# A change to a kernel

A Trainium2 kernel in raw Bass. Each change is traced through the code before it is run; then its result is given, and at the end why.

## The inputs

From the reference program:

~~~python
D_MODEL = 1024
BATCH = 1
SEQ = 256
DEPTH = 1
RET_HEADS = 4
RET_QK_DIM = 128
RET_V_DIM = 256
RET_CHUNK = 128
RET_QK_W = RET_HEADS * RET_QK_DIM
RET_V_W = RET_HEADS * RET_V_DIM
NA_HEADS = 8
NA_HEAD_DIM = 64
NA_W = NA_HEADS * NA_HEAD_DIM
GRID_W = 64
NA_WIN_ROWS = 8
NA_WIN_COLS = 16
NA_Q_BLOCK_COLS = 16
NA_K_BLOCK_COLS = 32
NA_REL_ROWS = 2 * NA_WIN_ROWS - 1
NA_REL_COLS = 2 * NA_WIN_COLS - 1
D_FF = 2816
RMS_EPS = 1e-6
ROPE_BASE = 10000.0
NEG_INF = -1e30
MIX_SPLITS = (RET_QK_W, RET_QK_W, RET_V_W, RET_V_W, NA_W, NA_W, NA_W, D_MODEL, D_MODEL)
MIX_IN_W = sum(MIX_SPLITS)
DEPTH_2 = 2
N_MIXERS = 2
N_A = (DEPTH_2 + 1) // 2
N_B = DEPTH_2 // 2
WIDTH = 3 * D_MODEL // 2
LRU_HEADS = 12
LRU_BLOCK = WIDTH // LRU_HEADS
CONV_A = 4
CONV_B = 3
LRU_C = 8.0
NORM_EPS = 1e-6
_drawn_inputs = setup_inputs
def setup_inputs(seed=0):
    out = dict(first_inputs(seed))
    for name, value in second_inputs(seed + 1).items():
        if name != "x":
            out[name + "_2"] = value
    return out
def setup_inputs(seed=0):
    import zlib
    import numpy as np
    out = dict(_drawn_inputs(seed))
    spreads = {}
    factors = {'na_rel_bias': 8.0,
     'ffn2_post_norm': 3.031,
     'norm_g_2': 3.491,
     'a_conv_b_2': 3.123,
     'a_gate_b_2': 8.0,
     'final_g_2': 2.836}
    for name, (base, spread) in spreads.items():
        noise = np.random.default_rng([zlib.crc32(name.encode()), seed]).standard_normal(out[name].shape)
        drawn = base * np.exp(spread * noise) if base else spread * noise
        out[name] = __import__('jax').numpy.asarray(drawn.astype(out[name].dtype))
    for name, factor in factors.items():
        out[name] = (out[name] * factor).astype(out[name].dtype)
    return out
~~~

## The kernel

This version passes the check below. Parts that the changes do not touch are left out, as marked.

~~~python
from contextlib import ExitStack
import numpy as np
import concourse.bass as bass
from concourse import mybir
F32 = mybir.dt.float32
F32R = mybir.dt.float32r
ALU = mybir.AluOpType
ACT = mybir.ActivationFunctionType
P = 128
S = 256
T = S // P
DM = 1024
KD = DM // P
FF = 2816
W2 = 1536
CH = W2 // P
RH, RQ, RV = 4, 128, 256
NH, ND = 8, 64
GW, GR = 64, S // 64
WIN = 16
REL_R, REL_C = 15, 31
EPS = 1e-6
BIG = 1e30
UNIT = 512
GROUP = 4 * UNIT
RING = 6
STAGES = [("f1_in", 22), ("f1_out", 11), ("mix_in", 26), ("na_out", 2), ("ret_out", 4), ("mix_out", 4),
          ("f2_in", 22), ("f2_out", 11), ("a_in", 12), ("a_out", 6), ("b_in", 24), ("b_out", 6)]
NG = sum(n for _, n in STAGES)
FIRST_GROUP = {name: sum(n for _, n in STAGES[:i]) for i, (name, _) in enumerate(STAGES)}
GROUPS = dict(STAGES)
ACC_READERS = {"f1_in": "V" * 11, "f1_out": "V", "mix_in": "AAAVVAAVVAAAA", "na_out": "V", "mix_out": "V",
               "f2_in": "V" * 11, "f2_out": "V", "a_in": "AA", "a_out": "V", "b_in": "V" * 12, "b_out": "V"}
ACC_ORDER = "".join(ACC_READERS.values())
FIRST_ACC = {}
for _name in ACC_READERS:
    FIRST_ACC[_name] = sum(len(v) for k, v in ACC_READERS.items() if k in FIRST_ACC)
FILL_COUNTS = [("t0", 4), ("f1_in", 11), ("t1", 4), ("nq", 2), ("nk", 2), ("rq", 2), ("rk", 2), ("rs", 4), ("rp", 4),
               ("yna", 2), ("yret", 4), ("merged", 4), ("t2", 4), ("f2_in", 11), ("t3", 4),
               ("a_in", 4), ("t4", 4), ("b_in", 12)]
FIRST_FILL = {name: sum(n for _, n in FILL_COUNTS[:i]) for i, (name, _) in enumerate(FILL_COUNTS)}
SPLIT_COUNTS = [("t0", 4), ("f1_in", 11), ("t1", 4), ("yna", 2), ("yret", 4), ("merged", 4), ("t2", 4),
                ("f2_in", 11), ("t3", 4), ("gate", 6), ("t4", 4), ("b_in", 12)]
FIRST_SPLIT = {name: sum(n for _, n in SPLIT_COUNTS[:i]) for i, (name, _) in enumerate(SPLIT_COUNTS)}
A_STRAIGHT, A_PAIRS = 4, 8
RELEASE = []
# ... lines 47 to 57 left out
NORMS = [(0, False, 0.0, None), (1, True, 0.5, "f1_out"), (2, True, 1.0, "mix_out"), (3, True, 0.5, "f2_out"),
         (4, False, 1.0, "a_out"), (5, False, 1.0, "b_out")]
NEXT_GROUP = [FIRST_GROUP[name] for name in ("f1_in", "mix_in", "f2_in", "a_in", "b_in")] + [NG]
class Chain:
    def __init__(self, engine, semaphore):
        self.engine, self.semaphore, self.base, self.n = engine, semaphore, 0, 0
    def __call__(self, instruction):
        instruction.then_inc(self.semaphore, 1)
        self.n += 1
        self.engine.wait_ge(self.semaphore, self.base + self.n)
def build(nc, weights, x_in, gains, ident_in, rot_in, colmask_in, dist_in, decay_in, lam_in, bias_in, gate_w_in,
          gate_b_in, conv_a_in, conv_ab_in, conv_b_in, out):
    with ExitStack() as ctx:
        base = nc.sbuf_base + (-nc.sbuf_base) % 32
        cursor = [base]
        def at(name, shape, dt, offset):
            return nc.alloc_sbuf_tensor_at(name, shape, dt, offset=offset)
        def sb(name, shape, dt=F32):
            size = 4 * int(np.prod(shape[1:]))
            size += -size % 32
            tensor = at(name, shape, dt, cursor[0])
            cursor[0] += size
            return tensor
        def sem(name):
            return ctx.enter_context(nc.semaphore(name))
        w_lo = at("w_lo", [P, RING, GROUP], F32R, cursor[0])
        raw = sb("raw", [P, RING, GROUP])
        w_hi = sb("w_hi", [P, RING, GROUP], F32R)
        xT_hi = sb("xT_hi", [P, KD, S], F32R)
        xT_lo = sb("xT_lo", [P, KD, S], F32R)
# ... lines 88 to 114 left out
        area = cursor[0] + (base - cursor[0]) % 1024
        temp_at = nc.sbuf_usable_end - 4 * T * DM - 64
        temp_at = temp_at() if callable(temp_at) else temp_at
        temp_at -= temp_at % 32
        assert temp_at - area >= 67584, temp_at - area
        tmp = at("tmp", [P, T, DM], F32, temp_at)
        hT_hi = at("hT_hi", [P, FF // P, S], F32R, area)
        hT_lo = at("hT_lo", [P, FF // P, S], F32R, area + 22528)
# ... lines 123 to 128 left out
        yretT_lo = at("yretT_lo", [P, KD, S], F32R, area + 8192)
        rqT = at("rqT", [P, RH, S], F32, area + 16384)
        rkT = at("rkT", [P, RH, S], F32, area + 20480)
        m_ret = at("m_ret", [P, T, DM], F32, area + 16384)
        rv = at("rv", [P, T, RH * RV], F32, area + 24576)
        ynaT_hi = at("ynaT_hi", [P, NH // 2, S], F32R, area + 24576)
        ynaT_lo = at("ynaT_lo", [P, NH // 2, S], F32R, area + 28672)
        decay = at("decay", [P, RH, T, S], F32, area + 32768)
        m_na = at("m_na", [P, T, DM], F32, area + 32768)
        y_ret = at("y_ret", [P, T, RH * RV], F32, area + 40960)
        y_na = at("y_na", [P, T, NH * ND], F32, area + 49152)
        stage = at("stage", [P, T, 512], F32, area + 53248)
        rot_b = at("rot_b", [P, T, 512], F32, area + 57344)
        dist = at("dist", [P, 2, T, S], F32, temp_at + 4096)
        bias_raw = at("bias_raw", [P, 2, GR, GW], F32, area + 61440)
        bias_m = at("bias_m", [P, 2, GR, GW], F32, area + 63488)
        neg_s = at("neg_s", [P, 2, S], F32, area + 65536)
        prob = at("prob", [P, 2, S], F32, temp_at)
        probT = at("probT", [P, 2, T, P], F32, temp_at + 2048)
        u = at("u", [P, CH, S], F32, area)
        ri = at("ri", [P, CH, 2, S], F32, area + 12288)
        av = at("av", [P, CH, S], F32, area + 36864)
        gate_w = at("gate_w", [P, CH, 2, P], F32, area + 51200)
        a_stage = [at("a_stage0", [P, T, 512], F32, area + 63488), at("a_stage1", [P, T, 512], F32, temp_at)]
        yg = at("yg", [P, 4, 512], F32, temp_at)
        yT_hi = at("yT_hi", [P, CH, S], F32R, area + 51200)
        yT_lo = at("yT_lo", [P, CH, S], F32R, area + 12288)
        b_gate = at("b_gate", [P, T, 256], F32, area)
        b_prod = at("b_prod", [P, 2, T, 256], F32, area + 2048)
        b_conv = at("b_conv", [P, S], F32, area + 6144)
        b_y = at("b_y", [P, 2, S], F32, area + 7168)
        acc = ctx.enter_context(nc.psum_tensor("acc", [P, T, 2, UNIT], F32))
        aux = ctx.enter_context(nc.psum_tensor("aux", [P, 4, UNIT], F32))
        landed = [sem(f"landed{i}") for i in range(RING)]
        half_landed, half_hi, half_lo = sem("half_landed"), sem("half_hi"), sem("half_lo")
        hi_done = sem("hi_done")
        lo_done = sem("lo_done")
        group_used = sem("group_used")
        acc_full = [sem(f"acc_full{t}") for t in range(T)]
        acc_free_act = [sem(f"acc_free_act{t}") for t in range(T)]
        acc_free_dve = [sem(f"acc_free_dve{t}") for t in range(T)]
        gate_ready = [sem(f"gate_ready{t}") for t in range(T)]
        bank_full = sem("bank_full")
        bank_hi = sem("bank_hi")
        bank_free = sem("bank_free")
        consts_in = sem("consts_in")
        x_landed = [sem(f"x_landed{t}") for t in range(T)]
        ident_landed = sem("ident_landed")
        gain0_landed = sem("gain0_landed")
# ... lines 178 to 215 left out
        pair_taken = sem("pair_taken")
        gate_tanh_ready = sem("gate_tanh_ready")
        q_ready = sem("q_ready")
        y_low = sem("y_low")
        mult_ready = sem("mult_ready")
        yg_ready = sem("yg_ready")
        b_y_ready = sem("b_y_ready")
        stored = sem("stored")
        def wait_acc_free(pe, t, n):
            a = ACC_ORDER[:n].count("A")
            v = n - a
            if a:
                pe.wait_ge(acc_free_act[t], a)
            if v:
                pe.wait_ge(acc_free_dve[t], v)
        def act_frees(t, instruction):
            instruction.then_inc(acc_free_act[t], 1)
        def pair_bank(b):
            return acc[:, b % 4 // 2, b % 2]
        block = ctx.enter_context(nc.Block())
        @block.sync
        def _(sp):
            sp.dma_start(x[:, 0, :], x_in[0:P, :]).then_inc(x_landed[0], 16)
            sp.dma_start(gain_pre[:], gains[0:1, :].partition_broadcast(P)).then_inc(gain0_landed, 16)
            for g in range(RING):
                if g == 0:
                    sp.dma_start(raw[:, 0, 0:GROUP // 2], weights[0][:, 0:GROUP // 2]).then_inc(half_landed, 16)
                    sp.dma_start(raw[:, 0, GROUP // 2:], weights[0][:, GROUP // 2:]).then_inc(landed[0], 16)
                else:
                    sp.dma_start(raw[:, g, :], weights[g]).then_inc(landed[g], 16)
                if g == 1:
                    sp.dma_start(x[:, 1, :], x_in[P:2 * P, :]).then_inc(x_landed[1], 16)
            for g in range(RING, NG):
                kind, n = RELEASE[g - RING]
                sp.wait_ge({"used": group_used, "acc": acc_full[1], "ret": ret_acc_full, "pair": pair_full}[kind], n)
                sp.dma_start(raw[:, g % RING, :], weights[g]).then_inc(landed[g % RING], 16)
            for t in range(T):
                for h in range(2):
# ... lines 254 to 258 left out
        def _(pool):
# ... lines 260 to 264 left out
            def load_gains(n, post, pre):
                if post is not None:
                    pool.dma_start(gain_post[:], gains[post:post + 1, :].partition_broadcast(P)).then_inc(gains_in, 16)
                pool.dma_start(gain_pre[:], gains[pre:pre + 1, :].partition_broadcast(P)).then_inc(gains_in, 16)
# ... lines 269 to 275 left out
            def load_bias(s):
                t, h = s // NH, s % NH
                if s >= 2:
                    pool.wait_ge(bias_ready, s - 1)
                for r in range(2):
                    first = GR - 1 - 2 * t - r
                    pool.dma_start(bias_raw[r * GW:(r + 1) * GW, s % 2], bias_in[:, h, first:first + GR, :])\
                        .then_inc(bias_in_s[s % 2], 16)
# ... lines 284 to 293 left out
            def mask_bias(s):
                pool.wait_ge(bias_in_s[s % 2], 32 * (s // 2 + 1))
                if s == 0:
                    pool.wait_ge(consts_in, 16 * 8)
                if s >= 2:
                    pool.wait_ge(s_reduced, s - 1)
                g.tensor_tensor(bias_m[:, s % 2], bias_raw[:, s % 2],
                                colmask[:].unsqueeze(1).to_broadcast([P, GR, GW]), ALU.add).then_inc(bias_ready, 1)
                if s + 2 < T * NH:
                    load_bias(s + 2)
            mask_bias(0)
            mask_bias(1)
            for n in range(2 * T):
                t = n % T
                pool.wait_ge(acc_free_dve[t], ACC_ORDER[:FIRST_ACC["mix_in"] + 4 + n // T].count("V"))
                g.tensor_tensor(stage[:, t], stage[:, t], rot_b[:, t], ALU.add).then_inc(rot_done, 1)
                mask_bias(n + 2)
            for s in range(2 * T + 2, T * NH):
# ... lines 312 to 318 left out
            def input_gates(chunks):
                for ch in chunks:
                    pool.wait_ge(g_taken, ch + 1)
                    step(g.tensor_tensor(ri[:, ch, 1], ri[:, ch, 1], u[:, ch], ALU.mult))
                    g.tensor_tensor(ri[:, ch, 1], ri[:, ch, 1], u[:, ch], ALU.add).then_inc(iu_ready, 1)
            input_gates(range(CH))
            pool.wait_ge(xn_ready, 20)
            load_gains(5, None, 8)
        @block.scalar
        def _(act):
# ... lines 329 to 331 left out
            def round_group(g):
                act.wait_ge(landed[g % RING], 16 * (g // RING + 1))
                a.activation(w_hi[:, g % RING], raw[:, g % RING], ACT.Copy).then_inc(hi_done, 1)
            def round_to(n):
                while split[0] < min(n, NG):
                    round_group(split[0])
                    split[0] += 1
            def take_hi(stage_name, n, dst, bank, source=None, scale=1.0):
                act.wait_ge(bank_full, FIRST_FILL[stage_name] + n + 1)
                a.activation(dst, source if source is not None else aux[:, bank], ACT.Copy, scale=scale)\
                    .then_inc(bank_hi, 1)
            def norm(n, post, factor, stage_name):
                def root(t, which):
                    c = which * 2 + t
                    step(a.activation(tmp[:, t], acc[:, t] if which == 0 else x[:, t], ACT.Square,
                                      accum_out=sumsq[:, c:c + 1]))
                    a.activation(std[:, c:c + 1], sumsq[:, c:c + 1], ACT.Sqrt, bias=eps1[:], scale=1.0 / DM)\
                        .then_inc(post_std if which == 0 else pre_std, 1)
                def first(t):
                    if post:
                        act.wait_ge(acc_full[t], FIRST_ACC[stage_name] + 1)
                        root(t, 0)
                def second(t):
                    if post:
                        act.wait_ge(x_ready, 2 * (n - 1) + t + 1)
                    elif n:
                        act.wait_ge(acc_free_dve[t], ACC_ORDER[:FIRST_ACC[stage_name] + 1].count("V"))
                    else:
                        act.wait_ge(x_landed[t], 16)
                    root(t, 1)
                def parts(t):
                    if n == 5:
                        return
                    for h in range(2):
                        take_hi(f"t{n}", 2 * t + h, xT_hi[:, 4 * h:4 * h + 4, t * P:(t + 1) * P], 2 * t + h,
                                source=aux[:, 2 * t + h].rearrange("p (c q) -> p c q", c=4))
                after = NEXT_GROUP[n]
                if n == 0:
                    second(0)
                    parts(0)
                    act.wait_ge(half_landed, 16)
                    a.activation(w_hi[:, 0, 0:GROUP // 2], raw[:, 0, 0:GROUP // 2], ACT.Copy).then_inc(half_hi, 1)
                    act.wait_ge(landed[0], 16)
                    a.activation(w_hi[:, 0, GROUP // 2:], raw[:, 0, GROUP // 2:], ACT.Copy).then_inc(hi_done, 1)
                    split[0] = 1
                    round_to(2)
# ... lines 378 to 390 left out
            def load_sqrt():
                a.activation(spare[:], zero[:], ACT.Sqrt).then_inc(sqrt_loaded, 1)
                loads[0] += 1
                act.wait_ge(sqrt_loaded, loads[0])
# ... lines 395 to 401 left out
            def swiglu(which, normed):
# ... lines 403 to 405 left out
                def silu(j, par, t):
                    act.wait_ge(acc_full[t], c0 + 1 + j)
                    if not (isinstance(j, int) and j == 0 and prods0 == 0):
                        act.wait_ge(acc_free_dve[t], prods0 + j)
                    a.activation(silu_g[:, t], acc[:, t, par, 0:256], ACT.Silu).then_inc(gate_ready[t], 1)
                def hidden_hi(j, par):
                    act.wait_ge(bank_full, f0 + 1 + j)
                    dst = hT_hi[:, bass.ds(2 * j, 2), :] if not isinstance(j, int) else hT_hi[:, 2 * j:2 * j + 2, :]
                    a.activation(dst, aux[:, par].rearrange("p (c q) -> p c q", c=2), ACT.Copy).then_inc(bank_hi, 1)
                def column(j, par, rounds):
                    rounds()
                    silu(j, par, 0)
                    if not (isinstance(j, int) and j == 0):
                        hidden_hi(j - 1, 1 - par)
                    silu(j, par, 1)
# ... lines 421 to 444 left out
            def exp_step(s):
                act.wait_ge(s_reduced, s + 1)
                if s >= 2:
                    act.wait_ge(pT_full, s - 1)
                a.activation(prob[:, s % 2], neg_s[:, s % 2], ACT.Exp, bias=neg_max[:, s:s + 1], scale=-1.0,
                             accum_out=prob_sum[:, s:s + 1]).then_inc(p_ready, 1)
            def ret_squares(h):
                act.wait_ge(bank_full, FIRST_FILL["rp"] + h + 1)
                for t in range(T):
                    i = a.activation(rot_b[:, t, 0:RV], aux[:, 0, t * RV:(t + 1) * RV], ACT.Square,
                                     accum_out=ret_sumsq[:, t, h:h + 1])
                    if t == 0:
                        step(i)
                    else:
                        i.then_inc(ret_sq, 1)
                act.wait_ge(ret_sq, h + 1)
            for c in range(13):
                for t in range(T):
# ... lines 463 to 467 left out
                    if c < 2:
                        if c:
                            act.wait_ge(bank_full, FIRST_FILL["nq"] + t + 1)
                        i = a.activation(stage[:, t], source, ACT.Copy, scale=ND ** -0.5 if c == 0 else 1.0)
                        act_frees(t, i)
                    elif c == 2:
                        act_frees(t, a.activation(nv[:, t], source, ACT.Copy))
                    elif c in (5, 6):
                        act_frees(t, a.activation(rv[:, t, (c - 5) * 512:(c - 4) * 512], source, ACT.Copy))
                    elif c in (7, 8):
                        i = a.activation(y_ret[:, t, (c - 7) * 512:(c - 6) * 512], source, ACT.Tanh, scale=0.5)
                        i.then_inc(gate_ready[t], 1)
                    elif c >= 9:
                        dst, col = (m_ret, c - 9) if c < 11 else (m_na, c - 11)
                        act_frees(t, a.activation(dst[:, t, col * 512:(col + 1) * 512], source, ACT.Tanh, scale=0.5))
                    if 3 <= slot < 3 + RH:
                        h = slot - 3
# ... lines 485 to 490 left out
                    if slot == 22:
                        a.activation(ret_std[:], ret_sumsq[:], ACT.Sqrt, bias=eps4[:], scale=4.0 / RV)\
                            .then_inc(ret_std_s, 1)
                    if slot == 24:
# ... lines 495 to 504 left out
            for t in range(T):
                for h in range(2):
                    take_hi("merged", 2 * t + h, xT_hi[:, 4 * h:4 * h + 4, t * P:(t + 1) * P], 2 * t + h,
                            source=aux[:, 2 * t + h].rearrange("p (c q) -> p c q", c=4), scale=0.5)
                if t == 0:
                    round_to(FIRST_GROUP["mix_out"] + 4)
# ... lines 511 to 515 left out
            def conv_start(f):
                if f < A_STRAIGHT:
                    act.wait_ge(bank_full, f0 + f + 1)
                else:
                    act.wait_ge(pair_full, f - A_STRAIGHT + 1)
                source = aux[:, f % 2] if f < A_STRAIGHT else pair_bank(f - A_STRAIGHT)
                for k in range(2):
                    ch = 2 * f + k
                    a.activation(u[:, ch], source[:, k * S:(k + 1) * S], ACT.Identity,
                                 bias=conv_ab[:, ch:ch + 1], scale=conv_a[:, ch, 3:4]).then_inc(conv_head, 1)
            def gates_of(ch):
                act.wait_ge(g_full, ch + 1)
                for k in range(2):
                    i = a.activation(ri[:, ch, k], aux[:, 2 + ch % 2, k * S:(k + 1) * S],
                                     ACT.Tanh if k else ACT.Sigmoid, bias=gate_b[:, ch, k:k + 1],
                                     scale=0.5 if k else 1.0)
                    if k == 1:
                        i.then_inc(g_taken, 1)
            def exp_tanh(ch):
                act.wait_ge(g_taken, ch + 1)
                a.activation(av[:, ch], ri[:, ch, 0], ACT.Exp, scale=lrate[:, ch:ch + 1]).then_inc(et_ready, 1)
                a.activation(ri[:, ch, 0], ri[:, ch, 0], ACT.Tanh, scale=lrate_half[:, ch:ch + 1]).then_inc(et_ready, 1)
            def gated_hi(n):
                act.wait_ge(yg_ready, n + 1)
                a.activation(yT_hi[:, 2 * n:2 * n + 2, :], yg[:, n % 4].rearrange("p (c q) -> p c q", c=2), ACT.Copy)\
                    .then_inc(bank_hi, 1)
            def root(m):
                act.wait_ge(et_ready, 8 * (m + 1))
                a.activation(ri[:, 4 * m:4 * m + 4, 0], ri[:, 4 * m:4 * m + 4, 0], ACT.Sqrt,
                             bias=zero[:], scale=-1.0).then_inc(mult_ready, 1)
            def stage_columns(c, t):
                act.wait_ge(acc_full[t], c0 + c + 1)
                act_frees(t, a.activation(a_stage[c][:, t], acc[:, t, c], ACT.Copy))
            def gate_tanh(p):
                act.wait_ge(pair_full, p + 3)
                if p >= 4:
                    act.wait_ge(y_low, p - 3)
                a.activation(yg[:, p % 4], pair_bank(p + 2), ACT.Tanh, scale=0.5).then_inc(gate_tanh_ready, 1)
            a_out = FIRST_GROUP["a_out"]
            round_to(g0 + 4)
            stage_columns(0, 0)
            round_to(g0 + 5)
            stage_columns(1, 0)
            round_to(g0 + 6)
            stage_columns(0, 1)
            round_to(g0 + 7)
            stage_columns(1, 1)
            conv_start(0)
            conv_start(1)
            round_to(g0 + 8)
            conv_start(2)
            conv_start(3)
            conv_start(4)
            gates_of(0)
            gates_of(1)
            round_to(g0 + 9)
            gates_of(2)
            gates_of(3)
            round_to(g0 + 10)
            conv_start(5)
            gates_of(4)
            gates_of(5)
            round_to(g0 + 11)
            gates_of(6)
            gates_of(7)
            gate_tanh(0)
            gates_of(8)
            gates_of(9)
            round_to(g0 + 12)
            gates_of(10)
            gates_of(11)
            for ch in range(4):
                exp_tanh(ch)
            gate_tanh(1)
            for ch in range(4, CH):
                exp_tanh(ch)
            gate_tanh(2)
            for four in range(3):
                root(four)
            round_to(a_out + 2)
            gate_tanh(3)
            gated_hi(0)
            gated_hi(1)
            gate_tanh(4)
            round_to(a_out + 3)
            gated_hi(2)
            gated_hi(3)
            gate_tanh(5)
            round_to(a_out + 4)
            gated_hi(4)
            gated_hi(5)
            round_to(a_out + 6)
            round_to(FIRST_GROUP["b_in"] + 1)
            load_sqrt()
            norm(*NORMS[4])
            g0, c0, f0 = FIRST_GROUP["b_in"], FIRST_ACC["b_in"], FIRST_FILL["b_in"]
            prods0 = ACC_ORDER[:c0].count("V")
            def b_gates(j, par, t):
                act.wait_ge(acc_full[t], c0 + 1 + j)
                act.wait_ge(acc_free_dve[t], prods0 + j)
                a.activation(b_gate[:, t, 0:P], acc[:, t, par, 2 * P:3 * P], ACT.Silu).then_inc(gate_ready[t], 1)
                a.activation(b_gate[:, t, P:2 * P], acc[:, t, par, 3 * P:4 * P], ACT.Copy).then_inc(gate_ready[t], 1)
            def b_hi(j, par):
                act.wait_ge(b_y_ready, 1 + j)
                dst = yT_hi[:, j, :] if isinstance(j, int) else yT_hi[:, bass.ds(j, 1), :].rearrange("p a q -> p (a q)")
                a.activation(dst, b_y[:, par], ACT.Copy).then_inc(bank_hi, 1)
            def b_column(j, par, rounds):
                rounds()
                b_gates(j, par, 0)
                if not (isinstance(j, int) and j == 0):
                    b_hi(j - 1, 1 - par)
                b_gates(j, par, 1)
# ... lines 628 to 642 left out
        def _(dve):
            v = nc.vector
            step = Chain(dve, dve_step)
            split = [0]
            def low_group(g, slot):
                dve.wait_ge(hi_done, g + 1)
                v.tensor_tensor(w_lo[:, slot], raw[:, slot], w_hi[:, slot].bitcast(F32), ALU.subtract)\
                    .then_inc(lo_done, 1)
            def low_to(n):
                while split[0] < min(n, NG):
                    low_group(split[0], split[0] % RING)
                    split[0] += 1
            def low_half(g, half):
                assert split[0] == g
                slot, part = g % RING, slice(half * GROUP // 2, (half + 1) * GROUP // 2)
                if g == 0 and half == 0:
                    dve.wait_ge(half_hi, 1)
                else:
                    dve.wait_ge(hi_done, g + 1)
                i = v.tensor_tensor(w_lo[:, slot, part], raw[:, slot, part], w_hi[:, slot, part].bitcast(F32),
                                    ALU.subtract)
                if half:
                    i.then_inc(lo_done, 1)
                    split[0] += 1
                elif g == 0:
                    i.then_inc(half_lo, 1)
            def take_lo(stage_name, q, dst, hi, source, scale=None):
                dve.wait_ge(bank_hi, FIRST_SPLIT[stage_name] + q + 1)
                if scale is None:
                    i = v.tensor_tensor(dst, source, hi.bitcast(F32), ALU.subtract)
                else:
                    i = v.scalar_tensor_tensor(dst, source, scale, hi.bitcast(F32), ALU.mult, ALU.subtract)
                i.then_inc(bank_free, 1)
            def norm(n, post, factor, stage_name):
# ... lines 677 to 743 left out
                def up(j, par, t):
                    dve.wait_ge(gate_ready[t], gate0 + 1 + j)
                    if not (isinstance(j, int) and j < 2):
                        dve.wait_ge(bank_full, f0 - 1 + j)
                    v.tensor_tensor(prod[:, par, t], acc[:, t, par, 256:512], silu_g[:, t], ALU.mult)\
                        .then_inc(acc_free_dve[t], 1)
                def hidden_lo(j, par):
                    chunks = slice(2 * j, 2 * j + 2) if isinstance(j, int) else bass.ds(2 * j, 2)
                    dve.wait_ge(bank_hi, q0 + 1 + j)
                    v.tensor_tensor(hT_lo[:, chunks, :], aux[:, par].rearrange("p (c q) -> p c q", c=2),
                                    hT_hi[:, chunks, :].bitcast(F32), ALU.subtract).then_inc(bank_free, 1)
                def column(j, par, lows):
                    lows()
                    up(j, par, 0)
                    if not (isinstance(j, int) and j == 0):
                        hidden_lo(j - 1, 1 - par)
                    up(j, par, 1)
# ... lines 761 to 782 left out
            def copy_fill(name, n, copies):
                dve.wait_ge(bank_full, FIRST_FILL[name] + n + 1)
                for k, (dst, src) in enumerate(copies):
                    i = v.tensor_copy(dst, src)
                i.then_inc(bank_free, 1)
            def heads_of(bank):
                return aux[:, bank].rearrange("p (c q) -> p c q", c=4)
            def rotate(t, par, n):
                source = acc[:, t, par].rearrange("p (h s i) -> p h s i", h=RH, s=2)
                turned = rot_b[:, t].rearrange("p (h s i) -> p h s i", h=RH, s=2)
                v.tensor_tensor(stage[:, t].rearrange("p (a i) -> p a i", a=2 * RH),
                                acc[:, t, par].rearrange("p (a i) -> p a i", a=2 * RH),
                                rot[:, t, 0:1].to_broadcast([P, 2 * RH, 64]), ALU.mult)
                v.tensor_tensor(turned[:, :, 0], source[:, :, 1], rot[:, t, 2:3].to_broadcast([P, RH, 64]), ALU.mult)
                i = v.tensor_tensor(turned[:, :, 1], source[:, :, 0], rot[:, t, 1:2].to_broadcast([P, RH, 64]),
                                    ALU.mult)
                i.then_inc(acc_free_dve[t], 1)
# ... lines 800 to 901 left out
            for t in range(T):
                dve.wait_ge(acc_full[t], FIRST_ACC["na_out"] + 1)
                dve.wait_ge(acc_free_act[t], ACC_ORDER[:FIRST_ACC["na_out"]].count("A"))
                v.scalar_tensor_tensor(m_na[:, t], m_na[:, t], 1.0, acc[:, t].rearrange("p h n -> p (h n)"),
                                       ALU.add, ALU.mult).then_inc(acc_free_dve[t], 1)
            for t in range(T):
                dve.wait_ge(acc_free_dve[t], ACC_ORDER[:FIRST_ACC["na_out"] + 1].count("V"))
# ... lines 909 to 911 left out
                for h in range(2):
                    part = slice(h * 512, (h + 1) * 512)
                    step(v.scalar_tensor_tensor(m_ret[:, t, part], m_ret[:, t, part], 1.0, aux[:, 2 * t + h],
                                                ALU.add, ALU.mult))
                    v.tensor_tensor(m_ret[:, t, part], m_ret[:, t, part], m_na[:, t, part], ALU.add)\
                        .then_inc(merged_ready, 1)
                if t == 0:
# ... lines 919 to 921 left out
                for h in range(2):
                    cols, chunks = slice(t * P, (t + 1) * P), slice(4 * h, 4 * h + 4)
                    take_lo("merged", 2 * t + h, xT_lo[:, chunks, cols], xT_hi[:, chunks, cols], heads_of(2 * t + h),
                            scale=0.5)
            norm(*NORMS[2])
            swiglu("f2")
            norm(*NORMS[3])
            g0, c0, f0 = FIRST_GROUP["a_in"], FIRST_ACC["a_in"], FIRST_FILL["a_in"]
            def conv_rest(f):
                dve.wait_ge(conv_head, 2 * f + 2)
                source = aux[:, f % 2] if f < A_STRAIGHT else pair_bank(f - A_STRAIGHT)
                for lag in (1, 2, 3):
                    for k in range(2):
                        ch = 2 * f + k
                        i = v.scalar_tensor_tensor(u[:, ch, lag:], source[:, k * S:(k + 1) * S - lag],
                                                   conv_a[:, ch, 3 - lag:4 - lag], u[:, ch, lag:], ALU.mult, ALU.add)
                        if k == 1 and lag < 3:
                            step(i)
                i.then_inc(bank_free if f < A_STRAIGHT else pair_taken, 1)
            def with_rate(m):
                four = slice(4 * m, 4 * m + 4)
                dve.wait_ge(et_ready, 8 * m + 8)
                dve.wait_ge(iu_ready, 4 * m + 4)
                v.scalar_tensor_tensor(ri[:, four, 1], av[:, four], 1.0, ri[:, four, 1], ALU.add, ALU.mult)\
                    .then_inc(q_ready, 1)
            def scans(m):
                four = slice(4 * m, 4 * m + 4)
                dve.wait_ge(mult_ready, m + 1)
                dve.wait_ge(q_ready, m + 1)
                step(v.scalar_tensor_tensor(ri[:, four, 1], ri[:, four, 1], 0.5, ri[:, four, 0], ALU.mult, ALU.mult))
                for ch in range(4 * m, 4 * m + 4):
                    i = v.tensor_tensor_scan(u[:, ch], av[:, ch], ri[:, ch, 1], 0.0, ALU.mult, ALU.add)
                step(i)
            def gate_product(p):
                dve.wait_ge(gate_tanh_ready, p + 1)
                v.scalar_tensor_tensor(yg[:, p % 4], yg[:, p % 4], 1.0, pair_bank(p + 2), ALU.add, ALU.mult)\
                    .then_inc(pair_taken, 1)
            def gated(n):
                dve.wait_ge(pair_taken, n + 3)
                v.scalar_tensor_tensor(yg[:, n % 4], yg[:, n % 4], 0.5,
                                       u[:, 2 * n:2 * n + 2].rearrange("p c q -> p (c q)"), ALU.mult, ALU.mult)\
                    .then_inc(yg_ready, 1)
            def gated_lo(n):
                dve.wait_ge(bank_hi, FIRST_SPLIT["gate"] + n + 1)
                v.tensor_tensor(yT_lo[:, 2 * n:2 * n + 2].rearrange("p c q -> p (c q)"), yg[:, n % 4],
                                yT_hi[:, 2 * n:2 * n + 2].rearrange("p c q -> p (c q)").bitcast(F32), ALU.subtract)\
                    .then_inc(y_low, 1)
            a_out = FIRST_GROUP["a_out"]
            low_to(g0 + 7)
            conv_rest(0)
            conv_rest(1)
            low_to(g0 + 8)
            conv_rest(2)
            conv_rest(3)
            conv_rest(4)
            low_to(g0 + 9)
            conv_rest(5)
            low_to(g0 + 10)
            gate_product(0)
            low_to(g0 + 12)
            with_rate(0)
            gate_product(1)
            with_rate(1)
            with_rate(2)
            gate_product(2)
            scans(0)
            gated(0)
            gated(1)
            low_to(a_out + 1)
            scans(1)
            gated_lo(0)
            gated_lo(1)
            gated(2)
            low_to(a_out + 2)
            gate_product(3)
            gated(3)
            scans(2)
            gate_product(4)
            gated(4)
            gated_lo(2)
            gated_lo(3)
            low_to(a_out + 3)
            gate_product(5)
            gated(5)
            gated_lo(4)
            gated_lo(5)
            low_to(a_out + 6)
            low_to(FIRST_GROUP["b_in"] + 1)
            norm(*NORMS[4])
            g0, c0, f0, q0 = FIRST_GROUP["b_in"], FIRST_ACC["b_in"], FIRST_FILL["b_in"], FIRST_SPLIT["b_in"]
            gate0 = GATES_F2 + 11
            def b_products(j, par, t):
                dve.wait_ge(gate_ready[t], j * 2 + (gate0 + 2))
                if not (isinstance(j, int) and j < 2):
                    dve.wait_ge(bank_full, f0 - 1 + j)
                v.tensor_tensor(b_prod[:, par, t], acc[:, t, par, 0:2 * P], b_gate[:, t], ALU.mult)\
                    .then_inc(acc_free_dve[t], 1)
            def tap(j, k):
                if isinstance(j, int):
                    return conv_b[:, j, k:k + 1]
                return conv_b[:, bass.ds(j, 1), k:k + 1].rearrange("p a b -> p (a b)")
            def b_short_conv(j, par):
                dve.wait_ge(bank_full, f0 + 1 + j)
                if not (isinstance(j, int) and j == 0):
                    dve.wait_ge(b_y_ready, j)
                p = aux[:, par, S:2 * S]
                step(v.tensor_scalar(b_conv[:], p, tap(j, 2), None, ALU.mult))
                step(v.scalar_tensor_tensor(b_conv[:, 1:], p[:, 0:S - 1], tap(j, 1), b_conv[:, 1:], ALU.mult, ALU.add))
                step(v.scalar_tensor_tensor(b_conv[:, 2:], p[:, 0:S - 2], tap(j, 0), b_conv[:, 2:], ALU.mult, ALU.add))
                v.tensor_tensor(b_y[:, par], aux[:, par, 0:S], b_conv[:], ALU.mult).then_inc(b_y_ready, 1)
            def b_lo(j, par):
                dve.wait_ge(bank_hi, q0 + 1 + j)
                one = (slice(j, j + 1) if isinstance(j, int) else bass.ds(j, 1))
                v.tensor_tensor(yT_lo[:, one, :].rearrange("p a q -> p (a q)"), b_y[:, par],
                                yT_hi[:, one, :].rearrange("p a q -> p (a q)").bitcast(F32), ALU.subtract)\
                    .then_inc(bank_free, 1)
            def b_column(j, par, lows):
                lows()
                b_products(j, par, 0)
                if not (isinstance(j, int) and j == 0):
                    b_short_conv(j - 1, 1 - par)
                b_products(j, par, 1)
                if not (isinstance(j, int) and j == 0):
                    b_lo(j - 1, 1 - par)
# ... lines 1046 to 1061 left out
        def _(pe):
            m = nc.tensor
            def product(dst, hi, lo, k, t, slot, unit, first, last):
                cols = slice(t * P, (t + 1) * P)
                w = slice(unit * UNIT, (unit + 1) * UNIT)
                m.matmul(dst, hi[:, k, cols], w_hi[:, slot, w], start=first, stop=False)
                m.matmul(dst, hi[:, k, cols], w_lo[:, slot, w], start=False, stop=False)
                return m.matmul(dst, lo[:, k, cols], w_hi[:, slot, w], start=False, stop=last)
            def column_tile(g, par, t, before_half=None):
                for half in range(2):
# ... lines 1072 to 1078 left out
                    for unit in range(4):
                        if by_halves and unit == 2:
                            pe.wait_ge(lo_done, 1)
                        i = product(acc[:, t, par], xT_hi, xT_lo, 4 * half + unit, t, (g + half) % RING, unit,
                                    half == 0 and unit == 0, half == 1 and unit == 3)
                    if t == 1 and half == 0:
                        i.then_inc(group_used, 1)
                i.then_inc(acc_full[t], 1)
            def wait_operand(fills):
                pe.wait_ge(bank_free, fills)
# ... lines 1089 to 1102 left out
            def acc_target(t, half):
                return acc[:, t, half]
            def norm_transposes(n):
                def run(t):
                    for h in range(2):
                        pe.wait_ge(xn_ready, 4 * n + 2 * t + h + 1)
                        if FIRST_FILL[f"t{n}"]:
                            pe.wait_ge(bank_free, FIRST_FILL[f"t{n}"])
                        for c in range(4):
                            i = m.transpose(aux[:, 2 * t + h, c * P:(c + 1) * P],
                                            tmp[:, t, (4 * h + c) * P:(4 * h + c + 1) * P], ident[:])
                        i.then_inc(bank_full, 1)
                return run
# ... lines 1116 to 1135 left out
                def operand(t):
                    return lambda half: wait_operand(FIRST_FILL[f"t{n}"] + 2 * t + half + 1)
# ... lines 1138 to 1140 left out
                def first_half(half):
                    if half and n == 0:
                        run(1)
                    operand(0)(half)
# ... lines 1145 to 1160 left out
                def hidden_transposes(j, par):
                    for t in range(T):
                        pe.wait_ge(acc_free_dve[t], prods0 + 1 + j)
                    pe.wait_ge(bank_free, f0 if isinstance(j, int) and j < 2 else f0 - 1 + j)
                    for c in range(2):
                        for t in range(T):
                            i = m.transpose(aux[:, par, c * S + t * P:c * S + (t + 1) * P],
                                            prod[:, par, t, c * P:(c + 1) * P], ident[:])
                    i.then_inc(bank_full, 1)
                def column(j, par):
                    for t in range(T):
                        pe.wait_ge(acc_free_dve[t], n_dve - 1 + j)
                        column_tile(g0 + 2 * j, par, t)
                        if t == 0:
                            hidden_transposes(j - 1, 1 - par)
# ... lines 1176 to 1179 left out
                def wait_chunk(g):
                    pe.wait_ge(bank_free, f0 + g + 1)
# ... lines 1182 to 1186 left out
            def transposes(bank, source, n_free):
                pe.wait_ge(bank_free, n_free)
                for c in range(4):
                    i = m.transpose(aux[:, bank, c * P:(c + 1) * P], source[:, c * P:(c + 1) * P], ident[:])
                i.then_inc(bank_full, 1)
            def scores(s):
                t, h = s // NH, s % NH
                if s:
                    pe.wait_ge(s_reduced, s)
                else:
                    pe.wait_ge(bank_free, FIRST_FILL["nk"] + 2)
                m.matmul(aux[:, 1, 0:S], nqT[h % 2][:, h // 2, t * P:(t + 1) * P], nkT[:, h // 2, :],
                         start=True, stop=True).then_inc(s_full, 1)
            def prob_transposes(s):
                pe.wait_ge(p_ready, s + 1)
                if s:
                    pe.wait_ge(pT_copied, s)
                for k in range(T):
                    i = m.transpose(aux[:, 2, k * P:(k + 1) * P], prob[:, s % 2, k * P:(k + 1) * P], ident[:])
                i.then_inc(pT_full, 1)
            def attend(s):
                pe.wait_ge(pT_copied, s + 1)
                if s:
                    pe.wait_ge(o_taken, s)
                h = s % NH
                for k in range(T):
                    i = m.matmul(aux[:, 3, 0:ND], probT[:, s % 2, k, :], nv[:, k, h * ND:(h + 1) * ND],
                                 start=k == 0, stop=k == T - 1)
                i.then_inc(o_full, 1)
# ... lines 1216 to 1277 left out
            def aux_target(t, half):
                return aux[:, 2 * t + half]
            def merged_transposes(t):
                for h in range(2):
                    pe.wait_ge(merged_ready, 2 * t + h + 1)
                    bank = 2 * t + h
                    for c in range(4):
                        i = m.transpose(aux[:, bank, c * P:(c + 1) * P],
                                        m_ret[:, t, (4 * h + c) * P:(4 * h + c + 1) * P], ident[:])
                    i.then_inc(bank_full, 1)
# ... lines 1288 to 1304 left out
            def staged_transposes(c):
                for t in range(T):
                    wait_acc_free(pe, t, c0 + c + 1)
                for f in (2 * c, 2 * c + 1):
                    pe.wait_ge(bank_free, f0 + max(0, f - 1))
                    for j in range(2):
                        for t in range(T):
                            col = (2 * (f % 2) + j) * P
                            i = m.transpose(aux[:, f % 2, j * S + t * P:j * S + (t + 1) * P],
                                            a_stage[c][:, t, col:col + P], ident[:])
                    i.then_inc(bank_full, 1)
            def lru_gates(ch):
                if ch < 8:
                    pe.wait_ge(bank_free, f0 + ch // 2 + 1)
                else:
                    pe.wait_ge(pair_taken, ch // 2 - 3)
                if ch >= 2:
                    pe.wait_ge(g_taken, ch - 1)
                if ch == 0:
                    pe.wait_ge(gate_w_in_s, 16)
                for k in range(2):
                    i = m.matmul(aux[:, 2 + ch % 2, k * S:(k + 1) * S], gate_w[:, ch, k], u[:, ch], start=True, stop=True)
                i.then_inc(g_full, 1)
# ... lines 1328 to 1354 left out
            pe.wait_ge(g_taken, CH)
            out_stage("a_out", yT_hi, yT_lo, CH, lambda n: pe.wait_ge(y_low, n + 1), lambda: None, 4,
                      free=lambda t: pe.wait_ge(pair_taken, 6 + 2 * t))
            g0, c0, f0 = FIRST_GROUP["b_in"], FIRST_ACC["b_in"], FIRST_FILL["b_in"]
            n_dve = ACC_ORDER[:c0].count("V")
            def b_transposes(j, par):
                for t in range(T):
                    pe.wait_ge(acc_free_dve[t], n_dve + 1 + j)
                if isinstance(j, int) and j < 2:
                    pe.wait_ge(bank_free, f0)
                else:
                    pe.wait_ge(b_y_ready, j - 1)
                for k in range(2):
                    for t in range(T):
                        i = m.transpose(aux[:, par, k * S + t * P:k * S + (t + 1) * P],
                                        b_prod[:, par, t, k * P:(k + 1) * P], ident[:])
                i.then_inc(bank_full, 1)
            def b_column(j, par):
                for t in range(T):
                    pe.wait_ge(acc_free_dve[t], n_dve - 1 + j)
                    column_tile(g0 + 2 * j, par, t)
                    if t == 0:
                        b_transposes(j - 1, 1 - par)
            first_columns(4, "b_in")
            b_transposes(0, 0)
            for j in range(2, 12):
                b_column(j, j % 2)
            out_stage("b_out", yT_hi, yT_lo, CH, lambda n: pe.wait_ge(bank_free, f0 + 2 * n + 2),
                      lambda: b_transposes(11, 1))
def _stream(inputs):
    def columns(w, order):
        w = w.reshape(KD, P, -1)[:, :, order]
        w = w.reshape(2, 4, P, order.shape[0], UNIT).transpose(3, 0, 2, 1, 4)
        return w.reshape(-1, P, GROUP)
    def pairs(w, order):
        w = w.reshape(KD, P, -1)[:, :, order]
        return w.transpose(2, 1, 0, 3).reshape(-1, P, GROUP)
    def rows(w):
        return w.reshape(-1, 2, P, DM).transpose(0, 2, 1, 3).reshape(-1, P, GROUP)
    def blocks(parts, width, at):
        each = at[1] // width
        return np.array([[p * at[1] + b * width + i for p in parts for i in range(width)] for b in range(each)])
# ... lines 1397 to 1411 left out
def _bias_windows(rel):
    rows = rel[:, REL_R // 2 - (GR - 1):REL_R // 2 + GR]
    padded = np.pad(rows, ((0, 0), (0, 0), (GW - 1 - REL_C // 2, GW - 1 - REL_C // 2)))
    return np.stack([padded[:, :, GW - 1 - c:2 * GW - 1 - c] for c in range(GW)])
def _by_chunk(v):
    v = np.asarray(v)
    return np.moveaxis(v.reshape(v.shape[:-1] + (CH, P)), (-1, -2), (0, 1))
def kernel(**inputs):
# ... lines 1420 to 1453 left out
    for name, value in arrays.items():
        arrays[name] = np.ascontiguousarray(value)
        args[name] = nc.dram_tensor(name, arrays[name].shape, F32, kind="ExternalInput").ap()
    args["out"] = nc.dram_tensor("out", (S, DM), F32, kind="ExternalOutput").ap()
# ... lines 1458 to 1461 left out
~~~

## The check

Each version is built for the chip and then run in the instruction-level simulator with its race detector on. The run must end, and the outputs must be finite and agree with the reference within bounds. A version can fail by a data race, a semaphore race, a deadlock, NaN or inf, wrong values, a read of memory that it has not written, or a refusal by the build. The simulator fills memory that was never written with NaN and refuses most reads of bytes that still belong to an earlier tile. The race detector takes semaphore waits and drains, with what follows from them, as order. Queue order serves between TensorE's matmuls and transposes, except in the row-tile case below; on another engine it does not order a compute instruction's write after an earlier compute instruction's read, whatever the distance. It also counts as data races, when nothing orders them, two engines on one PSUM bank and 32-partition quadrant, reads included; two matmuls from different row tiles of one tiling mode into one bank and quadrant; and two Pool instructions in which different Q7 cores both read or both write the same 16 partitions, the cores being counted from each operand's start partition. A wait on an engine's compute instruction covers its earlier compute instructions. Most reads of SBUF or PSUM bytes last written under another tensor's name are refused, padding included.

## Change 1, to the kernel above

~~~diff
--- before.py
+++ after.py
@@ -150,7 +150,9 @@
         av = at("av", [P, CH, S], F32, area + 36864)
         gate_w = at("gate_w", [P, CH, 2, P], F32, area + 51200)
         a_stage = [at("a_stage0", [P, T, 512], F32, area + 63488), at("a_stage1", [P, T, 512], F32, temp_at)]
-        yg = at("yg", [P, 4, 512], F32, temp_at)
+        yg_0 = at("yg_0", [P, 4, 512], F32, temp_at)
+        yg_4 = at("yg_4", [P, 2, 512], F32, area + 63488)
+        yg = [yg_0[:, n] for n in range(4)] + [yg_4[:, n] for n in range(2)]
         yT_hi = at("yT_hi", [P, CH, S], F32R, area + 51200)
         yT_lo = at("yT_lo", [P, CH, S], F32R, area + 12288)
         b_gate = at("b_gate", [P, T, 256], F32, area)
@@ -537,7 +539,7 @@
                 a.activation(ri[:, ch, 0], ri[:, ch, 0], ACT.Tanh, scale=lrate_half[:, ch:ch + 1]).then_inc(et_ready, 1)
             def gated_hi(n):
                 act.wait_ge(yg_ready, n + 1)
-                a.activation(yT_hi[:, 2 * n:2 * n + 2, :], yg[:, n % 4].rearrange("p (c q) -> p c q", c=2), ACT.Copy)\
+                a.activation(yT_hi[:, 2 * n:2 * n + 2, :], yg[n].rearrange("p (c q) -> p c q", c=2), ACT.Copy)\
                     .then_inc(bank_hi, 1)
             def root(m):
                 act.wait_ge(et_ready, 8 * (m + 1))
@@ -548,9 +550,7 @@
                 act_frees(t, a.activation(a_stage[c][:, t], acc[:, t, c], ACT.Copy))
             def gate_tanh(p):
                 act.wait_ge(pair_full, p + 3)
-                if p >= 4:
-                    act.wait_ge(y_low, p - 3)
-                a.activation(yg[:, p % 4], pair_bank(p + 2), ACT.Tanh, scale=0.5).then_inc(gate_tanh_ready, 1)
+                a.activation(yg[p], pair_bank(p + 2), ACT.Tanh, scale=0.5).then_inc(gate_tanh_ready, 1)
             a_out = FIRST_GROUP["a_out"]
             round_to(g0 + 4)
             stage_columns(0, 0)
@@ -581,7 +581,6 @@
             gate_tanh(0)
             gates_of(8)
             gates_of(9)
-            round_to(g0 + 12)
             gates_of(10)
             gates_of(11)
             for ch in range(4):
@@ -592,15 +591,15 @@
             gate_tanh(2)
             for four in range(3):
                 root(four)
-            round_to(a_out + 2)
             gate_tanh(3)
             gated_hi(0)
             gated_hi(1)
             gate_tanh(4)
+            split[0] += 2
             round_to(a_out + 3)
+            gate_tanh(5)
             gated_hi(2)
             gated_hi(3)
-            gate_tanh(5)
             round_to(a_out + 4)
             gated_hi(4)
             gated_hi(5)
@@ -954,18 +953,23 @@
                 step(i)
             def gate_product(p):
                 dve.wait_ge(gate_tanh_ready, p + 1)
-                v.scalar_tensor_tensor(yg[:, p % 4], yg[:, p % 4], 1.0, pair_bank(p + 2), ALU.add, ALU.mult)\
+                v.scalar_tensor_tensor(yg[p], yg[p], 1.0, pair_bank(p + 2), ALU.add, ALU.mult)\
                     .then_inc(pair_taken, 1)
             def gated(n):
                 dve.wait_ge(pair_taken, n + 3)
-                v.scalar_tensor_tensor(yg[:, n % 4], yg[:, n % 4], 0.5,
+                v.scalar_tensor_tensor(yg[n], yg[n], 0.5,
                                        u[:, 2 * n:2 * n + 2].rearrange("p c q -> p (c q)"), ALU.mult, ALU.mult)\
                     .then_inc(yg_ready, 1)
             def gated_lo(n):
                 dve.wait_ge(bank_hi, FIRST_SPLIT["gate"] + n + 1)
-                v.tensor_tensor(yT_lo[:, 2 * n:2 * n + 2].rearrange("p c q -> p (c q)"), yg[:, n % 4],
+                v.tensor_tensor(yT_lo[:, 2 * n:2 * n + 2].rearrange("p c q -> p (c q)"), yg[n],
                                 yT_hi[:, 2 * n:2 * n + 2].rearrange("p c q -> p (c q)").bitcast(F32), ALU.subtract)\
                     .then_inc(y_low, 1)
+            def both_parts(g):
+                assert split[0] == g
+                dve.wait_ge(landed[g % RING], 16 * (g // RING + 1))
+                v.tensor_copy(w_hi[:, g % RING], raw[:, g % RING]).then_inc(hi_done, 1)
+                low_to(g + 1)
             a_out = FIRST_GROUP["a_out"]
             low_to(g0 + 7)
             conv_rest(0)
@@ -979,30 +983,31 @@
             low_to(g0 + 10)
             gate_product(0)
             low_to(g0 + 12)
+            both_parts(a_out)
             with_rate(0)
             gate_product(1)
             with_rate(1)
+            both_parts(a_out + 1)
             with_rate(2)
             gate_product(2)
             scans(0)
             gated(0)
             gated(1)
-            low_to(a_out + 1)
+            gate_product(3)
             scans(1)
             gated_lo(0)
             gated_lo(1)
+            gate_product(4)
             gated(2)
-            low_to(a_out + 2)
-            gate_product(3)
             gated(3)
+            gate_product(5)
             scans(2)
-            gate_product(4)
-            gated(4)
             gated_lo(2)
             gated_lo(3)
             low_to(a_out + 3)
-            gate_product(5)
+            gated(4)
             gated(5)
+            low_to(a_out + 4)
             gated_lo(4)
             gated_lo(5)
             low_to(a_out + 6)
~~~

### Trace

1. The diff in order.
- Allocation: `yg` [P,4,512] at `temp_at` becomes `yg_0` (four buffers, same address) and `yg_4` (two buffers at `area + 63488`), joined in a Python list of six views.
- `gated_hi`: reads `yg[n]`.
- `gate_tanh`: writes `yg[p]` and loses `act.wait_ge(y_low, p - 3)`.
- ScalarE list: `round_to(g0 + 12)` is removed before `gates_of(10)`.
- ScalarE list: `round_to(a_out + 2)` is removed, `split[0] += 2` is added before `round_to(a_out + 3)`, and `gate_tanh(5)` moves ahead of `gated_hi(2)`.
- VectorE helpers: they index `yg[p]` or `yg[n]`. New `both_parts(g)` waits `landed`, copies `raw` to `w_hi`, increments `hi_done`, then calls `low_to(g + 1)`.
- VectorE list: `both_parts(a_out)` and `both_parts(a_out + 1)` are added, gate products move earlier, `gated(4)` moves later, and `low_to(a_out + 4)` is added.

2. Allocation. `yg_0` spans 4 * 2048 = 8192 bytes from `temp_at`, as `yg` did. `yg_4` spans 2 * 2048 = 4096 bytes, `area + 63488` to `area + 67584`. The assertion `temp_at - area >= 67584` keeps it below `tmp`. `a_stage0` has exactly those bytes, and `ri` (ends 36864), `av` (ends 49152) and `gate_w` or `yT_hi` (from 51200, `yT_hi` ends at 63488) stay clear of it. Space and overlap close.

3. Are the bytes of `yg_4` written under that name before being read, and is `a_stage0` finished by then? `gate_tanh(4)` writes `yg[4]` in full and `gate_product(4)` waits `gate_tanh_ready` >= 5. The last readers of `a_stage0` are the PE's `staged_transposes(0)`, which feed `conv_start(0)` and `conv_start(1)` through `bank_full`; ScalarE has waited for both long before `gate_tanh(4)`. This closes.

4. The dropped `y_low` wait protected the reuse of buffer `p % 4`. With six buffers for p = 0..5 there is no reuse, so nothing is left for it to order. For p = 0, `yg[0]` lies where `a_stage1` and `yg` already lay, so that access is unchanged.

5. Group numbers. The stage sums give `f1_out` 22, `mix_in` 33, `na_out` 59, `ret_out` 61, `mix_out` 65, `f2_in` 69, `f2_out` 91, `a_in` 102, `a_out` 114, `b_in` 120. So g0 = 102 and `a_in` owns groups 102 to 113. Its last group is g0 + 11 = 113, with ring slot 113 % 6 = 5.

6. Who rounds each group on ScalarE? `round_to(n)` runs `round_group(split[0])` up to n - 1.
- `round_to(g0 + 10)` = 112 does 111 as its last.
- `round_to(g0 + 11)` = 113, before `gates_of(6)`, does 112 and leaves `split[0]` = 113.
- The old `round_to(g0 + 12)` = 114 did group 113. It is gone.
- `split[0] += 2` gives 115, and `round_to(a_out + 3)` = 117 does 115 and 116.

Group 113 is never rounded by ScalarE, and 115 is claimed by both engines, since `both_parts(a_out + 1)` is also group 115. The step of 2 fits only a start of 114, which the removed line used to establish.

7. Could an earlier left-out line have rounded 113 already? Slot 5 held group 107 = g0 + 5. That is the second pair group: the two straight columns use 102 to 105, and the pairs use 106 to 113. The pair product with 107 targets `pair_bank(1)` = `acc[:, 0, 1]`, which `stage_columns(1, 0)` has to vacate. That call is printed after the left-out norm and after `round_to(g0 + 5)`. Group 113 cannot take the slot until 107 is used, so no rounding before the printed list can have reached it. All later `round_to` calls up to the faulty point are printed. The suspicion stands.

8. Does VectorE supply 113 itself? Its list runs `low_to(g0 + 10)`, `gate_product(0)`, `low_to(g0 + 12)`, then `both_parts(a_out)`. `low_to(114)` runs `low_group(112, 4)`, waiting `hi_done` >= 113, which ScalarE supplies. Next comes `low_group(113, 5)` with `dve.wait_ge(hi_done, g + 1)`, that is >= 114. `hi_done` counts one per group: group 0 increments it only for its second half, and each `round_group` once. After 112 it stands at 113. The VectorE increments sit in `both_parts`, behind this very wait.

9. Does ScalarE reach its next `hi_done` increment? After `round_to(g0 + 11)` it runs gates, `exp_tanh`, `gate_tanh(1)`, `gate_tanh(2)`, the roots, and `gate_tanh(3)`, which waits `pair_full` >= 6. At best it gets to `gated_hi(0)`: `act.wait_ge(yg_ready, 1)`. `yg_ready` is incremented only by `gated(n)` on VectorE, and `gated(0)` stands after `low_to(g0 + 12)`. The next rounding, `round_to(a_out + 3)`, stands after `gated_hi(0)`. If ScalarE stalls earlier instead, it is still short of the rounding. VectorE waits for 114 from ScalarE while ScalarE waits on VectorE: a closed cycle.

10. Could another engine break the cycle? Pool's `input_gates` increment only `iu_ready`. SP increments only `landed` and the store semaphore in the printed lines. The PE has no printed `hi_done` increment, and its product with group 113 needs the low part that VectorE has not made. `gate_tanh(5)` would need `pair_full` >= 8 from that product. Nothing raises `hi_done` to 114.

11. Remaining places. `both_parts` is legal: SBUF fp32 copied into an F32R tile on VectorE, with `low_group`'s `hi_done` wait behind the copy. Two engines incrementing `hi_done`, and the double write of slot 115 % 6 = 1, would be suspect for a semaphore or data race. All of those increments and writes lie beyond the stalled wait and never execute. Moving `gate_product(3)` forward leaves its `gate_tanh_ready` wait intact, but it too is never reached.

12. Weighing. The missing rounding of group 113 stalls VectorE on `hi_done` >= 114 on every schedule, before any new `yg_4` access or `both_parts` copy. The possible races over `hi_done` and group 115 come later in program order. The forecast is a run that stops with VectorE in `low_group(113, 5)` and ScalarE no further than `gated_hi(0)`.

Verdict before the run: it deadlocks (chance of passing: 2 in 100).

### Result

The version deadlocked.

~~~text
DeadlockException: Deadlock detected!
simulate(): machine quiescent with 20 timeline(s) still parked — deadlock:
  core 0 I-1383: parked on SemWait { wait: SyncWait { sync_type: semaphore, id: 172, ant_name: Some("yg_ready"), wait_mode: sem_ge_imm, wait_value: Some(1), wait_reg: None }, receive_overhead_ns: 8 }
  core 0 I-2552: parked on SemWait { wait: SyncWait { sync_type: semaphore, id: 109, ant_name: Some("hi_done"), wait_mode: sem_ge_imm, wait_value: Some(114), wait_reg: None }, receive_overhead_ns: 7 }
[cut]
~~~

## Trying a fix

Steps 6 to 9 of the trace found this fault. The printed `hi_done` wait for 114 is `low_group(113, 5)`; the `yg_ready` wait for 1 is `gated_hi(0)`. Group 113 needs its ScalarE rounding back, before `gates_of(10)`, which also makes `split[0] += 2` start from 114. The message is cut after these two.

~~~diff
--- before.py
+++ after.py
@@ -582,4 +582,5 @@
             gates_of(8)
             gates_of(9)
+            round_to(g0 + 12)
             gates_of(10)
             gates_of(11)
~~~

ScalarE now brings `hi_done` to 114, VectorE adds 115 and 116 for groups 114 and 115, and ScalarE resumes at 116. Its increment to 117 follows `gated_hi(1)`, hence both VectorE copies and their waits, so the shared count should not race. The six gate buffers and moved products close on the printed waits. The remaining risk is the first real run of `both_parts`, and `RELEASE`, which is left out; a pass is likely. Chance of passing: 87 in 100.

The patched version passed the check.

The pass bears out the missing rounding of group 113 and shows that the shared `hi_done` count and both `both_parts` copies hold in the simulator; the patched version was not run on a chip. The patch cures the fault without adding a new kind of wait. It gives up one part of the change, the removal of `round_to(g0 + 12)`, and keeps the six gate buffers, the moved products and VectorE's two groups.

## Why change 1 failed

A wait for at least a count needs increments that add up to that count from code that does not itself stand behind the wait. Here the rule follows from the code: `round_group` adds one to `hi_done` per group, and `low_group(g, slot)` waits for g + 1. Before the change, `round_to(g0 + 12)` gave group 113 its rounding ahead of `gated_hi(0)`.

A chip would hang too (not run): by the code the increment is never issued, and the Trainium skill's page "Debugging Trainium Hangs" names an unsatisfiable set of semaphore waits as a cause of hangs.

The trace in hindsight. Steps 6, 8 and 9 decided it: the missing rounding of 113, the wait for 114, and the return wait on `yg_ready`.

Step 10 has two false statements, neither touching the finding. "increment only `iu_ready`": `input_gates` also wraps its multiply in `step(...)`, on VectorE a `Chain` that increments a semaphore; Pool's own definition is left out. "SP increments only `landed` and the store semaphore": the printed lines also increment `x_landed`, `gain0_landed` and `half_landed`.

Step 7 placed groups on pair banks although the PE code of the pair products is left out; that the wait for 114 stayed parked shows `hi_done` below 114, so nothing had rounded 113 earlier.

The second fault in step 11, both engines claiming group 115, is absent from the patched version: there the skip covers 114 and 115. Two engines still increment `hi_done` there, and that version passed. By the printed lines ScalarE's increment for group 116 is ordered after VectorE's waits for 115 and 116, through `yg_ready`.

To carry over. When work items move from one engine to another by skipping a counter, compute the counter's value at the skip and check that every group has exactly one engine rounding it, in code that does not stand behind a wait that counts it.
